# A change to a kernel

A Trainium2 kernel in Tile. Each change is traced through the code before it is run; then its result is given, and at the end why.

## The inputs

From the reference program:

~~~python
D_MODEL = 1024
BATCH = 1
SEQ = 1024
DEPTH = 1
DEC_BATCH = 8
DEC_SEQ = 8
PAST_LEN = 8192
PAGE_SIZE = 128
EPS = 1e-6
POOL_WINDOWS = (2, 4, 8, 16)
N_POOL_GROUPS = len(POOL_WINDOWS)
D_POOL = D_MODEL // 2
POOL_GROUP = D_POOL // N_POOL_GROUPS
POOL_BUF = max(POOL_WINDOWS) - 1
SSM_EXPAND = 2
D_INNER = SSM_EXPAND * D_MODEL
HEAD_DIM = 64
N_HEADS = D_INNER // HEAD_DIM
N_BC_GROUPS = 4
HEADS_PER_GROUP = N_HEADS // N_BC_GROUPS
D_STATE = 128
CONV_W = 4
D_XBC = D_INNER + 2 * N_BC_GROUPS * D_STATE
CHUNK = 128
N_BRANCH = 2
SPLITS = (D_POOL, 2 * D_POOL, 2 * D_POOL + D_INNER, 2 * D_POOL + D_INNER + D_XBC,
          2 * D_POOL + D_INNER + D_XBC + N_HEADS)
IN_COLS = 2 * D_POOL + D_INNER + D_XBC + N_HEADS + N_BRANCH * D_MODEL
kernel_name = "pool_ssd_gated_hybrid_step"
_drawn_inputs = setup_inputs
def setup_inputs(seed: int = 0) -> dict:
    key = jax.random.key(seed)
    ks = jax.random.split(key, 24)
    nrm = lambda k, shape, s: jax.random.normal(k, shape, jnp.float32) * s
    dt0 = jnp.exp(jax.random.uniform(ks[13], (DEPTH, N_HEADS), jnp.float32, np.log(1e-3), np.log(1e-1)))
    return {
        "x_prompt": nrm(ks[0], (BATCH, SEQ, D_MODEL), 1.0),
        "x_sample": nrm(ks[1], (DEC_BATCH, DEC_SEQ, D_MODEL), 1.0),
        "state_pool": nrm(ks[2], (DEPTH, DEC_BATCH, POOL_BUF, D_POOL), 1.0),
        "state_conv": nrm(ks[3], (DEPTH, DEC_BATCH, CONV_W - 1, D_XBC), 1.0),
        "state_ssm": nrm(ks[4], (DEPTH, DEC_BATCH, N_HEADS, HEAD_DIM, D_STATE), 0.5),
        "c_prompt": nrm(ks[5], (BATCH, D_MODEL), 1.0),
        "c_sample": nrm(ks[6], (DEC_BATCH, D_MODEL), 1.0),
        "w_ada": nrm(ks[7], (DEPTH, D_MODEL, 3 * D_MODEL), 0.5 * D_MODEL ** -0.5),
        "b_ada": nrm(ks[8], (DEPTH, 3 * D_MODEL), 0.02),
        "norm_g": 1.0 + nrm(ks[9], (DEPTH, D_MODEL), 0.05),
        "w_in": nrm(ks[10], (DEPTH, D_MODEL, IN_COLS), D_MODEL ** -0.5),
        "conv_w": nrm(ks[11], (DEPTH, CONV_W, D_XBC), CONV_W ** -0.5),
        "conv_b": nrm(ks[12], (DEPTH, D_XBC), 0.02),
        "dt_bias": dt0 + jnp.log(-jnp.expm1(-dt0)),
        "a_log": jnp.log(jax.random.uniform(ks[14], (DEPTH, N_HEADS), jnp.float32, 1.0, 16.0)),
        "d_skip": 1.0 + nrm(ks[15], (DEPTH, N_HEADS), 0.1),
        "ssm_norm_g": 1.0 + nrm(ks[16], (DEPTH, D_INNER), 0.05),
        "pool_w": nrm(ks[17], (DEPTH, N_POOL_GROUPS, POOL_GROUP, POOL_GROUP), POOL_GROUP ** -0.5),
        "pool_scale": 1.0 + nrm(ks[18], (DEPTH, D_POOL), 0.1),
        "w_pool_out": nrm(ks[19], (DEPTH, D_POOL, D_MODEL), D_POOL ** -0.5),
        "w_ssm_out": nrm(ks[20], (DEPTH, D_INNER, D_MODEL), D_INNER ** -0.5),
        "w_o": nrm(ks[21], (DEPTH, D_MODEL, D_MODEL), D_MODEL ** -0.5),
        "final_g": 1.0 + nrm(ks[22], (D_MODEL,), 0.05),
    }
def setup_inputs(seed=0):
    import zlib
    import numpy as np
    out = dict(_drawn_inputs(seed))
    spreads = {}
    factors = {'d_skip': 8.0, 'ssm_norm_g': 7.011, 'pool_scale': 5.987}
    for name, (base, spread) in spreads.items():
        noise = np.random.default_rng([zlib.crc32(name.encode()), seed]).standard_normal(out[name].shape)
        drawn = base * np.exp(spread * noise) if base else spread * noise
        out[name] = __import__('jax').numpy.asarray(drawn.astype(out[name].dtype))
    for name, factor in factors.items():
        out[name] = (out[name] * factor).astype(out[name].dtype)
    return out
~~~

## The kernel

This version passes the check below. Parts that the changes do not touch are left out, as marked.

~~~python
from contextlib import ExitStack
import concourse.bass as bass
import concourse.tile as tile
from concourse import mybir
from concourse.masks import make_identity
from concourse._compat import with_exitstack
F32 = mybir.dt.float32
F32R = mybir.dt.float32r
AF = mybir.ActivationFunctionType
ALU = mybir.AluOpType
PSUM = bass.MemoryType.PSUM
DRAM = bass.MemoryType.DRAM
PRI = 0
PRIO = 2000
PW = (1,)
RAW = 3
# ... lines 17 to 24 left out
P = 128
D = 1024
KT = D // P
SEQ = 1024
NB = 8
NS = 64
T = SEQ + NS
DI = 2048
NH = 32
NG = 4
DP = 512
DX = 3072
CH = 128
NC = SEQ // CH
# ... lines 39 to 42 left out
GB = ((0, 384), (384, 352), (736, 352))
WINS = (2, 4, 8, 16)
HF, SB = T // 2, T // 4
FAR = 1e30
# ... lines 47 to 53 left out
):
    nc = tc.nc
    uid = [0]
    def nm(s):
        uid[0] += 1
        return f"{s}_{uid[0]}"
    cp = ctx.enter_context(tc.tile_pool(name="cp", bufs=1))
    wp = ctx.enter_context(tc.tile_pool(name="wp", bufs=3))
# ... lines 62 to 66 left out
    def open_(name, bufs, side="left"):
# ... lines 68 to 71 left out
        for _ in range(n):
# ... lines 73 to 75 left out
    right = tc.tile_pool(name="tf", bufs=1, side="right", reuse_waits="tile")
    tfp = right.__enter__()
    def H(shape=(P, T), dt=F32R):
        return hp.tile(list(shape), dt, tag="H", name=nm("H"))
    def PB():
        return psB.tile([P, 512], F32, tag="ps", name=nm("ps"))
    def PA():
        return psA.tile([P, 512], F32, tag="mm", name=nm("mm"))
    def const(shape, name, dt=F32):
        return cp.tile(shape, dt, tag=name, name=name)
    load = nc.sync.dma_start
    store_ = nc.scalar.dma_start
    mm = nc.tensor.matmul
    act = nc.scalar.activation
    V = nc.vector
    ident = const([P, P], "ident")
# ... lines 92 to 95 left out
    nc.gpsimd.affine_select(blk, blk, [[8, NB]], ALU.is_ge, 0.0, base=7, channel_multiplier=-1)
# ... lines 97 to 124 left out
    def split(raw, ncols=P):
        hi = wp.tile([P, 4, P], F32R, tag="whi", name=nm("whi"), bufs=4)
        lo = wp.tile([P, 4, P], F32R, tag="wlo", name=nm("wlo"), bufs=4)
# ... lines 128 to 130 left out
    def raw_(shape=(P, 4, P)):
        return wp.tile(list(shape), F32, tag="raw", name=nm("raw"), bufs=RAW)
    def prep(src, nk, gain=None):
# ... lines 134 to 164 left out
        px = PB()
# ... lines 166 to 177 left out
        for half in range(2):
# ... lines 179 to 181 left out
    tf = [None] * KT
    def x0_turn(k, after=None):
# ... lines 184 to 186 left out
        tf[k] = tfp.tile([P, T], F32, tag="tf", name=nm("tf"), bufs=8)
# ... lines 188 to 196 left out
        for half in range(2):
# ... lines 198 to 208 left out
    for half in range(2):
# ... lines 210 to 221 left out
    def h_group(g3):
# ... lines 223 to 228 left out
        for k in range(KT):
# ... lines 230 to 235 left out
            hi = hh_[k][:, o:o + w]
# ... lines 237 to 253 left out
                    low(k - LAG)
            else:
                low(k)
        if g3 == 0:
            for k in range(KT - LAG, KT):
# ... lines 259 to 264 stand in the diff
                hi, lo = w[k // 4]
                a, b = hi[:, k % 4, :], lo[:, k % 4, :]
                mm(ps[:, :n], a, rh[k][:, o:o + n], start=(k == 0), stop=False)
                mm(ps[:, :n], a, rl[k][:, o:o + n], start=False, stop=False)
# ... lines 269 to 274 stand in the diff
    def late_loads():
        va = sm.tile([120, P], F32, tag="stc", name="va")
        load(va[0:96, :], conv_w[0].rearrange("k (m p) -> (k m) p", p=P))
        load(va[96:120, :], conv_b[0].rearrange("(m p) -> m p", p=P))
        V.memset(dtb, 0.0)
# ... lines 280 to 289 left out
    def dram(name, shape):
        return dr.tile(list(shape), F32, tag=name, name=name)
    acs_d, E_d, dts_d = dram("acs_d", [NH, T]), dram("E_d", [NH, T]), dram("dts_d", [P, T])
    gs_d = [dram(f"gs{m}", [P, T]) for m in range(8)]
    gp_d = [dram(f"gp{m}", [P, T]) for m in range(8)]
    m1_d = [dram(f"m1{m}", [P, T]) for m in range(8)]
# ... lines 296 to 301 stand in the diff
        return lambda k, s: (hh_[4 * j + k][:, sl(s)], hl_[4 * j + k][:, sl(s)])
    def s_part(lst):
        return lambda k, s: (lst[k][:, 0, SB * s:SB * s + SB], lst[k][:, 1, SB * s:SB * s + SB])
    def combine():
        L_, R_ = slice(0, HF), slice(HF, T)
# ... lines 307 to 309 left out
        def part(lst, k, src, gps=False):
            lst[k] = hp.tile([P, 2, HF], F32R, tag="H", name=nm("S"))
            parts(src, lst[k][:, 0], lst[k][:, 1], gps)
        for k in range(4):
            a, b = tf[k], tf[k + 4]
            V.tensor_tensor(b[:, R_], a[:, R_], b[:, R_], ALU.add)
            V.tensor_tensor(a[:, R_], a[:, L_], a[:, R_], ALU.subtract)
# ... lines 317 to 323 stand in the diff
            part(S1, k, b[:, R_])
        for k in range(4):
            parts(tf[k + 4][:, L_], hh_[k][:, R_], hl_[k][:, R_], True)
    def pair_w(c0, c1):
        def run():
            with tc.high_priority(PRI):
                raws = []
                for j in range(2):
                    r = pa.tile([P, 4, 2, P], F32, tag="rawA", name=nm("rawA"), bufs=3)
                    rows_ = w_in[0, j * 512:(j + 1) * 512]
                    if c1 == c0 + P:
                        load(r, rows_[:, c0:c0 + 2 * P].rearrange("(k p) (t c) -> p k t c", p=P, c=P))
                    else:
                        for t, c in enumerate((c0, c1)):
                            load(r[:, :, t], rows_[:, c:c + P].rearrange("(k p) c -> p k c", p=P))
                    raws.append(r)
                b11, b12, b21, b22 = raws[0][:, :, 0], raws[0][:, :, 1], raws[1][:, :, 0], raws[1][:, :, 1]
                def diff(eng, x, y):
                    t = raw_()
                    eng.tensor_tensor(t, x, y, ALU.subtract)
                    return t
                w = [split(b11)]
                t1 = diff(V, b12, b11)
                t2 = diff(V, b22, t1)
                w.append(split(t2))
# ... lines 349 to 357 stand in the diff
                mm(p, hi, ah, start=(k == 0), stop=False)
                mm(p, hi, al, start=False, stop=False)
                mm(p, lo, ah, start=False, stop=(k == 3))
            with tc.high_priority(PRI):
                use(s, p)
    def strassen(w, d0, d1):
        def tmp(tag):
            return pa.tile([P, 2, SB], F32, tag=tag, name=nm(tag))
        def add(x, y):
# ... lines 367 to 385 left out
    def pair(c0, c1, f0, f1):
        def run(w):
            its = [f0, f1]
            strassen(w, *[next(it) for it in its])
            for it in its:
                for _ in it:
                    pass
        return (pair_w(c0, c1), run)
    def to_dram(func, dst):
        def done(o, n, comb, buf):
            s = (o % HF) // SB
            comb(buf[:, s])
            act(buf[:, s], buf[:, s], func)
            if s:
                store_(dst[:, o + n - HF:o + n], buf.rearrange("p s n -> p (s n)"))
        yield done
    def dt_w():
        raw = [raw_() for _ in range(2)]
# ... lines 404 to 430 left out
        def done(o, n, comb, buf):
            e = min(o + n, SEQ) - o
            comb(up[:, 15 + o:15 + o + e], 0, e)
            if e < n:
                comb(us[:, :, 15:23], e, n, lambda t: t.rearrange("p (b t) -> p b t", t=8))
# ... lines 436 to 476 left out
    def zp_unit(gi):
        sz = GA([P, T])
        def done(o, n, comb, buf):
            comb(sz[:, o:o + n])
            act(sz[:, o:o + n], sz[:, o:o + n], AF.Silu)
# ... lines 482 to 484 left out
    def first_unit(w):
        tags = iter(("s1", "u2", "u3", "c2", "s1", "u2"))
        def sink(dst):
            def done(o, n, ps):
                buf = pa.tile([P, HF], F32, tag=next(tags), name=nm("g0"))
                act(buf[:, :n], ps[:, :n], AF.Sigmoid)
                store_(dst[:, o:o + n], buf[:, :n])
# ... lines 492 to 498 left out
    CW_ = SEQ + 3 + 11 * NB
    def conv_unit(mc, dst):
        rp = GA([P, CW_ + 8])
# ... lines 502 to 508 left out
        def done(o, n, comb, buf):
            e = min(o + n, SEQ) - o
            comb(rp[:, 3 + o:3 + o + e], 0, e)
            if e < n:
                comb(seg[:, :, 3:11], e, n, lambda t: t.rearrange("p (b t) -> p b t", t=8))
# ... lines 514 to 518 left out
        nc.tensor.transpose(ps[:27, :P], t27, ident)
        o27 = sm.tile([27, P], F32, tag="o27", name=nm("o27"))
        act(o27, ps[:27, :P], AF.Copy)
        store_(new_conv_p[0, 0, :, mc * P:(mc + 1) * P], o27[0:3])
# ... lines 523 to 529 stand in the diff
        s64 = sm.tile([P, NB, 8], F32, tag="rsm", name=nm("s64"))
        act(d[:, :SEQ], d[:, :SEQ], AF.Silu)
        act(s64, d[:, SEQ + 3:CW_].rearrange("p (b t) -> p b t", t=11)[:, :, 0:8], AF.Silu)
        store_(dst[:, :SEQ], d[:, :SEQ])
        store_(dst[:, SEQ:], s64.rearrange("p b t -> p (b t)"))
    def dt_end():
        nc.gpsimd.memset(mask, 1.0)
        nc.gpsimd.affine_select(mask, mask, [[1, P]], ALU.is_ge, 0.0, base=0, channel_multiplier=-1)
        nc.gpsimd.memset(maskS, 1.0)
        nc.gpsimd.affine_select(maskS, maskS, [[8, NB], [1, 8]], ALU.is_ge, 0.0, base=0, channel_multiplier=-1)
# ... lines 540 to 543 left out
        F = 9 * NH
        s0 = sp.tile([P, 8 * P], F32, tag="dec", name="s0", bufs=2)
        s1 = sp.tile([P, NS], F32, tag="bt", name="s1", bufs=2)
        load(s0, dts_d[:, :SEQ])
        load(s1, dts_d[:, SEQ:])
        def tmp(tag, bufs):
            return sp.tile([P, 512], F32, tag=tag, name=nm(tag), bufs=bufs)[:, :F]
        x = tmp("xd", 2)
        for c0 in (0, 4, 8):
# ... lines 553 to 555 left out
            cs = range(c0, min(c0 + 4, 9))
            for c in cs:
                n = P if c < 8 else NS
                nc.tensor.transpose(ps[:n, (c - c0) * P:(c - c0 + 1) * P], s0[:, c * P:c * P + n] if c < 8 else s1, ident)
# ... lines 560 to 566 stand in the diff
        V.tensor_scalar(q, e, 2.0, None, ALU.add)
        V.reciprocal(q, q)
        V.tensor_tensor(e, e, q, ALU.mult)
        V.tensor_tensor(s2, e, e, ALU.mult)
# ... lines 571 to 586 left out
        pt = PB()
        mm(pt[:, :256], ones, a[:, :256], start=True, stop=True)
        mm(pt[:NS, 256:F], blkS, a[:NS, 256:F], start=True, stop=True)
        ac = acT.rearrange("p c h -> p (c h)")
        wd = wdT.rearrange("p c h -> p (c h)")
        for n, f in ((P, slice(0, 256)), (NS, slice(256, F))):
# ... lines 593 to 603 stand in the diff
        V.tensor_copy(wd3.rearrange("p a h -> p (a h)"), ps[:96, :2 * NH])
        act(Elb.rearrange("p c h -> p (c h)"), pt[:, :256], AF.Exp, scale=-1.0)
        for c0 in range(0, 9, 4):
            cs = range(c0, min(c0 + 4, 9))
            n = sum(P if c < 8 else NS for c in cs)
            ps = PB()
            for c in cs:
                m = P if c < 8 else NS
                nc.tensor.transpose(ps[:NH, (c - c0) * P:(c - c0) * P + m], acT[:m, c, :], ident[:m, :m])
# ... lines 613 to 621 stand in the diff
        m = 4 * g + 2 * i
        return pair(cc(m), cc(m + 1), conv_unit(m, xbc_d[g][:, 2 * i]), conv_unit(m + 1, xbc_d[g][:, 2 * i + 1]))
    def bcpair(g):
        return pair(cc(16 + g), cc(20 + g), conv_unit(16 + g, xbc_d[g][:, 4]), conv_unit(20 + g, xbc_d[g][:, 5]))
# ... lines 626 to 631 left out
    gpairs += [gpair(C_G + D + m * P, AF.Sigmoid, gs_d[m:m + 2]) for m in range(2, 8, 2)]
    light = zpairs + gpairs
    heavy = [upair(3)]
    for g in range(NG):
# ... lines 636 to 642 stand in the diff
        nxt = 0
        done_w = 0
        for i, (pf, run) in enumerate(units):
            if pf is not None:
                while nxt < len(widx) and nxt <= done_w + ahead:
                    pend[widx[nxt]] = units[widx[nxt]][0]()
                    nxt += 1
                done_w += 1
                run(pend.pop(i))
            else:
                run(None)
    def plain(f):
        return (None, lambda w: f())
    def weave(main, side):
        out, j = [], 0
        for i, u in enumerate(main):
            out.append(u)
            e = (i + 1) * len(side) // len(main)
            out += side[j:e]
            j = e
        return out
    def to_conv():
        nonlocal right
        right.__exit__(None, None, None)
        right = tc.tile_pool(name="ga", bufs=1, side="right", reuse_waits="tile")
        gas.append(right.__enter__())
    def to_ssd():
        nonlocal right, sp, mask, maskS, blkS, dtT, acT, wdT, wd3, blk3, Elb
        right.__exit__(None, None, None)
        right = tc.tile_pool(name="sp", bufs=2, side="right", reuse_waits="tile")
        sp = right.__enter__()
        def one(shape, name):
            return sp.tile(shape, F32, tag=name, name=name, bufs=1)
        mask, maskS, blkS = one([P, P], "mask"), one([NS, NB, 8], "maskS"), one([NS, NS], "blkS")
        dtT, acT, wdT = one([P, 9, NH], "dtT"), one([P, 9, NH], "acT"), one([P, 9, NH], "wdT")
        wd3, blk3, Elb = one([96, 2, NH], "wd3"), one([96, 4], "blk3"), one([P, NC, NH], "Elb")
        with tc.high_priority(PRIO):
            dt_end()
    sp = mask = maskS = blkS = dtT = acT = wdT = wd3 = blk3 = Elb = None
    h_group(0)
    x_norm(1)
    x_norm(2)
# ... lines 685 to 692 stand in the diff
    yp4 = open_("yp4", 4)
    ck = open_("ck", 1)
    def G(shape=(P, T), dt=F32):
        return gp.tile(list(shape), dt, tag="G", name=nm("G"))
    def R(shape=(P, T), dt=F32):
        return gp.tile(list(shape), dt, tag="R", name=nm("R"), bufs=2)
    def Y4(dt=F32R):
        return yp4.tile([P, 4, T], dt, tag="Y", name=nm("Y"))
    sq_acc = gp.tile([P, T], F32, tag="sq", name="sq_acc", bufs=1)
    acc = [None] * 8
    yh, yl = [None] * NG, [None] * NG
# ... lines 704 to 707 left out
    def gate_w(i):
        half, kk = divmod(i, 2)
        out = []
        for r in range(4):
            tag = ("raw", "raw", "whi", "wlo")[r]
            raw = wp.tile([P, 512], F32, tag=tag, name=nm("gw"), bufs=RAW if r < 2 else 4)
# ... lines 714 to 717 left out
    def gate_part(i):
        half, kk = divmod(i, 2)
        def run(w):
            if kk == 0:
                pg[0] = PB()
            for r in range(4):
                mm(pg[0][32 * r:32 * r + 32, :], scT[:, 4 * kk + r, :], w[r], start=(kk == 0), stop=(kk == 1))
            if kk:
                if half == 0:
                    g4.append(G([P, D]))
# ... lines 728 to 733 stand in the diff
        load(bg, b_ada[0, 2 * D:3 * D].partition_broadcast(NB + 1))
        for r in range(4):
            store_(gate_r[r], g4[0][32 * r:32 * r + NB + 1, :])
            gr = G([NB + 1, D])
# ... lines 738 to 740 left out
    def p_split():
        ph, pl = Y4(), Y4()
        for gi in range(4):
            y = R()
            load(y, yp_d[gi])
            act(ph[:, gi], y, AF.Copy)
            V.tensor_tensor(pl[:, gi], y, ph[:, gi].bitcast(F32), ALU.subtract)
        ph_.extend(ph[:, gi] for gi in range(4))
        pl_.extend(pl[:, gi] for gi in range(4))
    ph_, pl_ = [], []
    def P_unit(m):
        def run(w):
            sg = R()
# ... lines 754 to 926 stand in the diff
            acc[m] = G()
            def done(o, n, ps, a=acc[m]):
                act(a[:, o:o + n], ps[:, :n], AF.Copy)
        else:
# ... lines 931 to 951 stand in the diff
    def M(shape=(P, T), dt=F32):
        return mp.tile(list(shape), dt, tag="m", name=nm("m"))
    rstd = sq_acc
    for o, n in BLK:
# ... lines 956 to 964 left out
    def wo_prep(k, mem):
        if k < 4:
            hi, lo = w4[0][:, k, :D], w4[1][:, k, :D]
        else:
            hi, lo = mem((P, D), F32R), mem((P, D), F32R)
        for half in range(2):
            c = slice(half * 512, half * 512 + 512)
# ... lines 972 to 978 stand in the diff
        act(sh[:, 0:NS], acc[k][:, SEQ:], AF.Copy)
        V.tensor_tensor(sh[:, NS:P], acc[k][:, SEQ:], sh[:, 0:NS].bitcast(F32), ALU.subtract)
        def sample_mm():
            for part in wo[k]:
# ... lines 983 to 986 left out
        hi, lo = mem((P, SEQ), F32R), mem((P, SEQ), F32R)
# ... lines 988 to 991 left out
    def m_done(m):
        r = R()
        load(r, gs_d[m])
        nc.gpsimd.tensor_tensor(r, r, rstd, ALU.mult)
        mt = M()
        load(mt, m1_d[m])
        a = acc[m]
# ... lines 999 to 1011 stand in the diff
                m_split(m, M if m < 4 else G)
            if m < 6:
                with tc.high_priority(PRIO):
                    samples[m]()
        return (pf, run)
    run_units([tail_unit(m) for m in range(8)])
    y4 = [Y4(), Y4()]
    slots = [y[:, q] for y in y4 for q in range(4)]
    def late(shape, dt=F32R):
# ... lines 1021 to 1027 left out
        return wp.tile([P, 512], F32, tag=tag, name=nm("half"), bufs=4)
# ... lines 1029 to 1036 left out
    for half in range(2):
# ... lines 1038 to 1047 left out
        for half in range(2):
# ... lines 1049 to 1053 left out
        for half in range(2):
# ... lines 1055 to 1057 left out
        act(xs_, gsm, AF.Square, accum_out=sso[:, 8:9])
# ... lines 1059 to 1064 left out
        for half in range(2):
            store_(ysr[:, half * 512:half * 512 + 512], gsm[64 * half:64 * half + 64])
    sample = sample_rows()
    for i in range(8):
# ... lines 1069 to 1076 left out
            q, s3 = gp.tile([P, T], F32, tag="sq", name="q", bufs=1)[:, :D], const([P, 4], "s3")
        rl = sso[:, i:i + 1]
# ... lines 1079 to 1116 left out
def kernel(**inputs):
# ... lines 1118 to 1122 left out
    for name in _INS:
        a = _np.ascontiguousarray(inputs[name])
        arrays[f"in_{name}"] = a
        args.append(nc.dram_tensor(f"in_{name}", a.shape, mybir.dt.from_np(a.dtype), kind="ExternalInput").ap())
    for i, (shape, dtype) in enumerate(_OUTS):
        dt = mybir.dt.from_np(_np.dtype(dtype))
        args.append(nc.dram_tensor(f"out_{i}", shape, dt, kind="ExternalOutput").ap())
# ... lines 1130 to 1133 left out
~~~

## The check

Each version is built for the chip and then run in the instruction-level simulator with its race detector on. The run must end, and the outputs must be finite and agree with the reference within bounds. A version can fail by a data race, a semaphore race, a deadlock, NaN or inf, wrong values, a read of memory that it has not written, or a refusal by the build. The simulator fills memory that was never written with NaN and refuses most reads of bytes that still belong to an earlier tile. Tile gives a tile its slot at its first write; tiles of one tag take their slots in the order in which the code first writes them, while other ready work may be reordered; a deadlock over slots is found when the kernel is built.

## Change 1, to the kernel above

~~~diff
--- before.py
+++ after.py
@@ -259,6 +259,9 @@
                 hl_[k] = H()
                 low(k)
     def gemm(w, rh, rl, nk, done, blocks=GB):
+        for _ in gemm_(w, rh, rl, nk, done, blocks):
+            pass
+    def gemm_(w, rh, rl, nk, done, blocks=GB):
         for o, n in blocks:
             ps = PA()
             for k in range(nk):
@@ -269,6 +272,7 @@
                 mm(ps[:, :n], b, rh[k][:, o:o + n], start=False, stop=(k == nk - 1))
             with tc.high_priority(PRI):
                 done(o, n, ps)
+            yield
     dtb = const([P, 2], "dtb")
     Dv = const([P, 16], "Dv")
     cvT = pa.tile([P, 120], F32, tag="cvT", name="cvT")
@@ -296,6 +300,7 @@
     yp_d = [dram(f"yp{m}", [P, T]) for m in range(4)]
     z_d = [dram(f"z{g}", [P, 4, T]) for g in range(NG)]
     xbc_d = [dram(f"xbc{g}", [P, 6, T]) for g in range(NG)]
+    ys_d = [dram(f"ys{g}", [P, 4, NS]) for g in range(NG)]
     S2, S1, S3 = [None] * 4, [None] * 4, [None] * 4
     def a_part(i, j):
         sl = lambda s: slice(HF * i + SB * s, HF * i + SB * s + SB)
@@ -317,7 +322,7 @@
             V.tensor_tensor(a[:, L_], b[:, R_], a[:, L_], ALU.subtract)
             part(S2, k, a[:, L_])
         for k in range(4):
-            part(S3, k, tf[k][:, R_], True)
+            part(S3, k, tf[k][:, R_])
         for k in range(4):
             a, b = tf[k], tf[k + 4]
             V.tensor_tensor(b[:, L_], b[:, L_], a[:, L_], ALU.subtract)
@@ -349,9 +354,11 @@
                 w += [split(diff(nc.gpsimd, b22, b12)), split(t1), split(b21), split(diff(nc.gpsimd, t2, b21)), split(b22)]
             return w
         return run
+    turn = [0]
     def product(w, A, use):
         for s in range(2):
-            p = PA()[:, :SB]
+            turn[0] ^= 1
+            p = (PA if turn[0] else PB)()[:, :SB]
             for k in range(4):
                 hi, lo = w[0][:, k], w[1][:, k]
                 ah, al = A(k, s)
@@ -523,7 +530,7 @@
         store_(new_conv_s[0, :, :, mc * P:(mc + 1) * P], o27[3:27])
         n = CW_ - 3
         d = GA([P, CW_])
-        V.tensor_scalar(d[:, :n], rp[:, 0:n], cvT[:, mc:mc + 1], cvT[:, 96 + mc:97 + mc], ALU.mult, ALU.add)
+        act(d[:, :n], rp[:, 0:n], AF.Identity, scale=cvT[:, mc:mc + 1], bias=cvT[:, 96 + mc:97 + mc])
         for k in range(1, 4):
             V.scalar_tensor_tensor(d[:, :n], rp[:, k:k + n], cvT[:, 24 * k + mc:24 * k + mc + 1], d[:, :n],
                                    ALU.mult, ALU.add)
@@ -560,7 +567,7 @@
             V.tensor_reduce(x[:, c0 * NH:(c0 + len(cs)) * NH].rearrange("p (c h) -> p c h", h=NH),
                             ps[:, :len(cs) * P].rearrange("p (c r h) -> p c h r", r=4, h=NH),
                             axis=mybir.AxisListType.X, op=ALU.add)
-        r, e, q, s2, p = tmp("xd", 2), tmp("xw", 1), tmp("h0", 2), tmp("h0", 2), tmp("hT", 1)
+        r, e, q, s2, p = tmp("xd", 2), tmp("xw", 1), tmp("h0", 3), tmp("h0", 3), tmp("hT", 1)
         V.tensor_scalar(r, x, 0.0, None, ALU.max)
         act(e, x, AF.Abs)
         e_ins = act(e, e, AF.Exp, scale=-1.0)
@@ -593,11 +600,11 @@
             V.tensor_copy(ac[:n, f], pa_[:n, f])
             V.tensor_tensor(wd[:n, f], pt[:n, f], ac[:n, f], ALU.subtract)
             act(wd[:n, f], wd[:n, f], AF.Exp, scale=-1.0)
+            V.tensor_tensor(wd[:n, f], wd[:n, f], dt[:n, f], ALU.mult)
         sel3 = sp.tile([NS, 2, 3, 32], F32, tag="hst", name="sel3", bufs=2)
         for hf in range(2):
             nc.gpsimd.tensor_copy(sel3[:, hf], ident[:NS, 32 * hf:32 * hf + 32].unsqueeze(1).to_broadcast([NS, 3, 32]))
-        wdt = tmp("yt", 1)[:NS, :NH]
-        V.tensor_tensor(wdt, wdT[:NS, 8, :], dtT[:NS, 8, :], ALU.mult)
+        wdt = wdT[:NS, 8, :]
         ps = PB()
         for hf in range(2):
             mm(ps[:96, hf * NH:(hf + 1) * NH], sel3[:, hf].rearrange("p r i -> p (r i)"), wdt, start=True, stop=True)
@@ -613,9 +620,134 @@
             at = sp.tile([P, 512], F32, tag="xd", name=nm("at"), bufs=2)[:NH]
             V.tensor_copy(at[:, :n], ps[:NH, :n])
             store_(acs_d[:, c0 * P:c0 * P + n], at[:, :n])
-            E = sp.tile([P, 512], F32, tag="h0", name=nm("E"), bufs=2)[:NH]
+            E = sp.tile([P, 512], F32, tag="h0", name=nm("E"), bufs=3)[:NH]
             act(E[:, :n], at[:, :n], AF.Exp, scale=-1.0)
             store_(E_d[:, c0 * P:c0 * P + n], E[:, :n])
+    SSTEPS = 12
+    def decays(dec, g, c):
+        S = P if c < NC else NS
+        load(dec, acs_d[8 * g:8 * g + 8, c * P:c * P + S].partition_broadcast(S))
+        if c < NC:
+            nc.gpsimd.affine_select(dec, dec, [[0, 8], [1, P]], ALU.is_ge, FAR, base=0, channel_multiplier=-1)
+        else:
+            dS = dec.rearrange("p h (b i) -> p h b i", i=8)
+            nc.gpsimd.affine_select(dS, dS, [[0, 8], [8, NB], [1, 8]], ALU.is_ge, FAR, base=0, channel_multiplier=-1)
+            nc.gpsimd.affine_select(dS, dS, [[0, 8], [-8, NB], [0, 8]], ALU.is_ge, FAR, base=0, channel_multiplier=1)
+        for h in range(8):
+            act(dec[:, h], dec[:, h], AF.Exp, bias=acT[:S, c, 8 * g + h:8 * g + h + 1], scale=-1.0)
+    def load_E(E2, g, c):
+        S = P if c < NC else NS
+        for hh in range(2):
+            load(E2[64 * hh:64 * hh + 64],
+                 E_d[8 * g:8 * g + 8, c * P:c * P + S].rearrange("(q h) t -> h q t", h=2)[hh].partition_broadcast(64))
+    def inner(xd, dec, S):
+        pi = PB()
+        for h in range(8):
+            q, hh = divmod(h, 2)
+            mm(pi[64 * hh:64 * hh + 64, q * S:(q + 1) * S], xd[:S, h, :], dec[:S, h], start=True, stop=True)
+        return pi[:, :4 * S].rearrange("p (q i) -> p q i", i=S)
+    def spt(shape, tag, bufs, dt=F32):
+        return sp.tile(list(shape), dt, tag=tag, name=nm(tag), bufs=bufs)
+    def ssd_samples(g):
+        S = NS
+        xb = spt([P, 6, NS], "hst", 2)
+        load(xb, xbc_d[g][:, :, SEQ:])
+        Bf, Cf = xb[:, 4], xb[:, 5]
+        E2 = spt([P, 4, NS], "hst", 2)
+        load_E(E2, g, NC)
+        dec = spt([P, 8, P], "dec", 2)[:NS, :, :NS]
+        decays(dec, g, NC)
+        h0s = {}
+        def h0_load(j):
+            hf, q = divmod(j, 4)
+            h0 = spt([P, 4, P], "h0", 3)
+            load(h0, state_ssm[0, 4 * hf:4 * hf + 4, 8 * g + 2 * q:8 * g + 2 * q + 2].rearrange("b h p n -> (h p) b n"))
+            h0s[j] = h0
+        h0_load(0)
+        yield
+        px = PB()
+        for q in range(4):
+            nc.tensor.transpose(px[:S, q * P:(q + 1) * P], xb[:, q], ident)
+        pc = PB()
+        mm(pc[:S, :S], Bf, Cf, start=True, stop=True)
+        xd = spt([P, 8, 64], "xd", 2)
+        V.tensor_tensor(xd[:S], px[:S].rearrange("p (h d) -> p h d", d=64),
+                        dtT[:S, NC, 8 * g:8 * g + 8].unsqueeze(2).to_broadcast([S, 8, 64]), ALU.mult)
+        V.tensor_tensor(dec, dec, pc[:S, :S].unsqueeze(1).to_broadcast([S, 8, S]), ALU.mult)
+        h0_load(1)
+        yield
+        t = spt([P, 4, P], "xd", 2)[:, :, :NS]
+        for q in range(4):
+            act(t[:, q], xb[:, q], AF.Copy, scale=Dv[:, 4 * g + q:4 * g + q + 1])
+        V.tensor_tensor(t, inner(xd, dec, S), t, ALU.add)
+        for hf in range(2):
+            rep = spt([P, 5, 2, 3, 16], "yt", 1).rearrange("p q a r i -> p q (a r i)").rearrange(
+                "p q (r i) -> p q r i", i=32)
+            nc.gpsimd.tensor_copy(rep, xb[:, 0:5, 32 * hf:32 * hf + 32].unsqueeze(2).to_broadcast([P, 5, 3, 32]))
+            px = PB()
+            for q in range(4):
+                nc.tensor.transpose(px[:96, q * P:(q + 1) * P], rep[:, q].rearrange("p r i -> p (r i)"), ident)
+            pb = PB()
+            nc.tensor.transpose(pb[:96, :P], rep[:, 4].rearrange("p r i -> p (r i)"), ident)
+            xs = spt([P, 8, 64], "xw", 1)
+            V.tensor_tensor(xs[:96], px[:96].rearrange("p (h d) -> p h d", d=64),
+                            wd3[:, hf, 8 * g:8 * g + 8].unsqueeze(2).to_broadcast([96, 8, 64]), ALU.mult)
+            xh = spt([P, 512], "dec", 2, F32R)
+            xsf = xs.rearrange("p h d -> p (h d)")
+            act(xh[:96], xsf[:96], AF.Copy)
+            V.tensor_tensor(xh[64:96], xsf[64:96], xh[64:96].bitcast(F32), ALU.subtract)
+            bx = spt([P, P], "bt", 2, F32R)
+            act(bx[:96], pb[:96, :P], AF.Copy)
+            V.tensor_tensor(bx[32:64], pb[32:64, :P], bx[32:64].bitcast(F32), ALU.subtract)
+            Bb = spt([P, 4, P], "dec", 2, F32R)
+            V.tensor_tensor(Bb[:96], bx[:96].bitcast(F32).unsqueeze(1).to_broadcast([96, 4, P]),
+                            blk3.unsqueeze(2).to_broadcast([96, 4, P]), ALU.mult)
+            cz = spt([P, 4, 32], "cz", 2)
+            V.memset(cz, 0.0)
+            V.tensor_copy(cz[:, :, 0:8], Cf[:, 32 * hf:32 * hf + 32].rearrange("p (b i) -> p b i", i=8))
+            po = None
+            hts = {}
+            for q in range(5):
+                if q < 4:
+                    j = 4 * hf + q
+                    if j + 2 < 8:
+                        h0_load(j + 2)
+                    pt = PB()
+                    for b in range(4):
+                        nc.tensor.transpose(pt[:, b * P:(b + 1) * P], h0s[j][:, b, :], ident)
+                    hts[q] = spt([P, 512], ("hT", "yt")[q % 2], 1)
+                    act(hts[q], pt, AF.Copy)
+                if q > 0:
+                    r = q - 1
+                    h0 = h0s.pop(4 * hf + r)
+                    if po is None:
+                        po = PB()
+                    for b in range(4):
+                        mm(po[32 * b:32 * b + 32, r * P:(r + 1) * P], cz[:, b, :], hts[r][:, b * P:(b + 1) * P],
+                           start=True, stop=True)
+                    pu = PB()
+                    mm(pu, xh[:96, r * P:(r + 1) * P], Bb[:96].rearrange("p b n -> p (b n)"), start=True, stop=True)
+                    for b in range(4):
+                        cc_ = 32 * hf + 8 * b + 7
+                        V.scalar_tensor_tensor(h0[:, b, :], h0[:, b, :], E2[:, r, cc_:cc_ + 1],
+                                               pu[:, b * P:(b + 1) * P], ALU.mult, ALU.add)
+                    store_(new_ssm_s[0, 4 * hf:4 * hf + 4, 8 * g + 2 * r:8 * g + 2 * r + 2]
+                           .rearrange("b h p n -> (h p) b n"), h0)
+                if q < 4:
+                    yield
+            yo = spt([P, 512], "hT", 1)
+            act(yo, po, AF.Copy)
+            pn = PB()
+            for q in range(4):
+                nc.tensor.transpose(pn[:, q * P:(q + 1) * P], yo[:, q * P:(q + 1) * P], ident)
+            tn = spt([P, 4, P], "yt", 1)[:, :, :32]
+            V.tensor_tensor(tn.rearrange("p q (b i) -> p q b i", i=8),
+                            pn.rearrange("p (q b i) -> p q b i", q=4, i=32)[:, :, :, 0:8],
+                            E2[:, :, 32 * hf:32 * hf + 32].rearrange("p q (b i) -> p q b i", i=8), ALU.mult)
+            th = t[:, :, 32 * hf:32 * hf + 32]
+            V.tensor_tensor(th, th, tn, ALU.add)
+            yield
+        store_(ys_d[g], t)
     def cc(m):
         return C_X + m * P
     def xpair(g, i):
@@ -636,7 +768,7 @@
         heavy += [xpair(g, 0), xpair(g, 1), bcpair(g)]
         if g < 3:
             heavy.append(upair(2 - g))
-    LAST = 3
+    LAST = 6
     def run_units(units, ahead=1):
         pend = {}
         widx = [i for i, u in enumerate(units) if u[0] is not None]
@@ -685,8 +817,9 @@
     units = [(lambda: w_first, first_unit), plain(late_loads), (dt_w, dt_unit), plain(combine), plain(to_conv), light[0]]
     units.append(plain(lambda: load(new_pool_s[0, :, 0:7, :], state_pool[0, :, 8:15, :])))
     units += weave(heavy, light[1:-LAST])
-    units.append(plain(to_ssd))
-    units += light[-LAST:]
+    units += [plain(to_ssd), light[-LAST]]
+    units += weave(light[1 - LAST:], [plain(lambda it=it: next(it, None)) for it in
+                                      [it for g in range(NG) for it in [ssd_samples(g)] * SSTEPS]])
     run_units(units)
     close(2)
     gp = open_("gp", 8)
@@ -728,6 +861,7 @@
                 act(g4[0][:, half * 512:half * 512 + 512], pg[0], AF.Copy)
                 if half:
                     gate_end()
+            yield
         return (lambda: gate_w(i), run)
     def gate_end():
         bg = G([NB + 1, D])
@@ -754,173 +888,99 @@
             load(sg, gp_d[m])
             def done(o, n, ps):
                 V.tensor_tensor(sg[:, o:o + n], ps[:, :n], sg[:, o:o + n], ALU.mult)
-            gemm(w, ph_, pl_, 4, done)
+            yield from gemm_(w, ph_, pl_, 4, done)
             store_(m1_d[m], sg)
         return (lambda: prep(w_pool_out[0, :, m * P:(m + 1) * P], 4), run)
     hst = [None] * NG
-    def ckt(shape, tag, bufs=1, dt=F32):
-        return ck.tile(list(shape), dt, tag=tag, name=nm(tag), bufs=bufs)
-    def ssd_chunk(g, c):
-        S = P if c < NC else NS
+    def ckt(shape, tag, bufs=2):
+        return ck.tile(list(shape), F32, tag=tag, name=nm(tag), bufs=bufs)
+    def finish(g, o, S, v, sz):
+        V.tensor_tensor(v, v, sz, ALU.mult)
+        act(sz, v, AF.Square)
+        nc.gpsimd.tensor_tensor(sz[:, 0:2], sz[:, 0:2], sz[:, 2:4], ALU.add)
+        sa = sq_acc[:, o:o + S]
+        if g == 0:
+            nc.gpsimd.tensor_tensor(sa, sz[:, 0], sz[:, 1], ALU.add)
+        else:
+            nc.gpsimd.tensor_tensor(sz[:, 0], sz[:, 0], sz[:, 1], ALU.add)
+            nc.gpsimd.tensor_tensor(sa, sa, sz[:, 0], ALU.add)
+        yhc = yh[g][:, :, o:o + S]
+        act(yhc, v, AF.Copy)
+        nc.gpsimd.tensor_tensor(yl[g][:, :, o:o + S], v, yhc.bitcast(F32), ALU.subtract)
+    def sample_end(g):
+        sz = ckt([P, 4, P], "sz")[:, :, :NS]
+        load(sz, z_d[g][:, :, SEQ:])
+        v = ckt([P, 4, P], "v")[:, :, :NS]
+        load(v, ys_d[g])
+        finish(g, SEQ, NS, v, sz)
+    def chunk(g, c):
         o = c * P
-        xb = ckt([P, 6, P], "xb", 2)
-        load(xb[:, :, :S], xbc_d[g][:, :, o:o + S])
-        Bf, Cf = xb[:, 4, :S], xb[:, 5, :S]
-        dec = sp.tile([P, 8, P], F32, tag="dec", name=nm("dec"))
-        load(dec[:S, :, :S], acs_d[8 * g:8 * g + 8, o:o + S].partition_broadcast(S))
-        if c < NC:
-            nc.gpsimd.affine_select(dec, dec, [[0, 8], [1, P]], ALU.is_ge, FAR, base=0, channel_multiplier=-1)
-        else:
-            dS = dec[:S, :, :S].rearrange("p h (b i) -> p h b i", i=8)
-            nc.gpsimd.affine_select(dS, dS, [[0, 8], [8, NB], [1, 8]], ALU.is_ge, FAR, base=0, channel_multiplier=-1)
-            nc.gpsimd.affine_select(dS, dS, [[0, 8], [-8, NB], [0, 8]], ALU.is_ge, FAR, base=0, channel_multiplier=1)
+        xb = ckt([P, 6, P], "xb")
+        load(xb, xbc_d[g][:, :, o:o + P])
+        Bf, Cf = xb[:, 4], xb[:, 5]
+        dec = spt([P, 8, P], "dec", 2)
+        decays(dec, g, c)
         if c > 0:
-            E2 = ckt([P, 4, P], "E2", 2)
-            for hh in range(2):
-                load(E2[64 * hh:64 * hh + 64, :, :S],
-                     E_d[8 * g:8 * g + 8, o:o + S].rearrange("(q h) t -> h q t", h=2)[hh].partition_broadcast(64))
-        sz = ckt([P, 4, P], "sz", 2)
-        load(sz[:, :, :S], z_d[g][:, :, o:o + S])
+            E2 = ckt([P, 4, P], "E2")
+            load_E(E2, g, c)
+        sz = ckt([P, 4, P], "sz")
+        load(sz, z_d[g][:, :, o:o + P])
+        yield
         px = PB()
         for q in range(4):
-            nc.tensor.transpose(px[:S, q * P:(q + 1) * P], xb[:, q, :S], ident)
-        pxv = px[:S].rearrange("p (h d) -> p h d", d=64)
-        xd = sp.tile([P, 8, 64], F32, tag="xd", name=nm("xd"))
-        V.tensor_tensor(xd[:S], pxv, dtT[:S, c, 8 * g:8 * g + 8].unsqueeze(2).to_broadcast([S, 8, 64]), ALU.mult)
+            nc.tensor.transpose(px[:, q * P:(q + 1) * P], xb[:, q], ident)
+        pbc = PB()
+        nc.tensor.transpose(pbc[:, :P], Bf, ident)
+        mm(pbc[:, P:2 * P], Bf, Cf, start=True, stop=True)
+        pxv = px.rearrange("p (h d) -> p h d", d=64)
+        heads = slice(8 * g, 8 * g + 8)
+        xd = spt([P, 8, 64], "xd", 2)
+        V.tensor_tensor(xd, pxv, dtT[:, c, heads].unsqueeze(2).to_broadcast([P, 8, 64]), ALU.mult)
+        xw = spt([P, 8, 64], "xw", 1)
+        V.tensor_tensor(xw, pxv, wdT[:, c, heads].unsqueeze(2).to_broadcast([P, 8, 64]), ALU.mult)
+        V.tensor_tensor(dec, dec, pbc[:, P:2 * P].unsqueeze(1).to_broadcast([P, 8, P]), ALU.mult)
+        bt = spt([P, P], "bt", 2)
+        act(bt, pbc[:, :P], AF.Copy)
         xD = ckt([P, 4, P], "xD")
         for q in range(4):
-            act(xD[:, q, :S], xb[:, q, :S], AF.Copy, scale=Dv[:, 4 * g + q:4 * g + q + 1])
-        if c < NC:
-            xw = sp.tile([P, 8, 64], F32, tag="xw", name=nm("xw"), bufs=1)
-            nc.gpsimd.tensor_tensor(xw, xd, wdT[:, c, 8 * g:8 * g + 8].unsqueeze(2).to_broadcast([P, 8, 64]), ALU.mult)
-            pb = PB()
-            nc.tensor.transpose(pb[:S, :P], Bf, ident)
-            bt = sp.tile([P, P], F32, tag="bt", name=nm("bt"), bufs=2)
-            act(bt, pb[:, :P], AF.Copy)
-        pc = PB()
-        mm(pc[:S, :S], Bf, Cf, start=True, stop=True)
-        for h in range(8):
-            act(dec[:S, h, :S], dec[:S, h, :S], AF.Exp, bias=acT[:S, c, 8 * g + h:8 * g + h + 1], scale=-1.0)
-        V.tensor_tensor(dec[:S, :, :S], dec[:S, :, :S], pc[:S, :S].unsqueeze(1).to_broadcast([S, 8, S]), ALU.mult)
-        pi = PB()
-        for h in range(8):
-            q, hh = divmod(h, 2)
-            mm(pi[64 * hh:64 * hh + 64, q * S:(q + 1) * S], xd[:S, h, :], dec[:S, h, :S], start=True, stop=True)
-        if c == NC:
-            t = sp.tile([P, 4, P], F32, tag="xd", name=nm("yt"))
-            rep = R([P, 5, 2, 3, 32])
-            for q in range(5):
-                nc.gpsimd.tensor_copy(rep[:, q], xb[:, q, :S].rearrange("p (a i) -> p a i", i=32)
-                                      .unsqueeze(2).to_broadcast([P, 2, 3, 32]))
-            for hf in range(2):
-                px = PB()
-                for q in range(4):
-                    nc.tensor.transpose(px[:96, q * P:(q + 1) * P], rep[:, q, hf].rearrange("p a i -> p (a i)"), ident)
-                pb = PB()
-                nc.tensor.transpose(pb[:96, :P], rep[:, 4, hf].rearrange("p a i -> p (a i)"), ident)
-                xs = sp.tile([P, 8, 64], F32, tag="xw", name=nm("xs"), bufs=1)
-                V.tensor_tensor(xs[:96], px[:96].rearrange("p (h d) -> p h d", d=64),
-                                wd3[:, hf, 8 * g:8 * g + 8].unsqueeze(2).to_broadcast([96, 8, 64]), ALU.mult)
-                xh = sp.tile([P, 512], F32R, tag="yt", name=nm("xh"), bufs=1)
-                xsf = xs.rearrange("p h d -> p (h d)")
-                act(xh[:96], xsf[:96], AF.Copy)
-                V.tensor_tensor(xh[64:96], xsf[64:96], xh[64:96].bitcast(F32), ALU.subtract)
-                bx = sp.tile([P, P], F32R, tag="bt", name=nm("bx"), bufs=2)
-                act(bx[:96], pb[:96, :P], AF.Copy)
-                V.tensor_tensor(bx[32:64], pb[32:64, :P], bx[32:64].bitcast(F32), ALU.subtract)
-                Bb = sp.tile([P, 4, P], F32R, tag="dec", name=nm("Bb"))
-                V.tensor_tensor(Bb[:96], bx[:96].bitcast(F32).unsqueeze(1).to_broadcast([96, 4, P]),
-                                blk3.unsqueeze(2).to_broadcast([96, 4, P]), ALU.mult)
-                cz = ckt([P, 4, 32], "cz", 2)
-                V.memset(cz, 0.0)
-                V.tensor_copy(cz[:, :, 0:8], Cf[:, 32 * hf:32 * hf + 32].rearrange("p (b i) -> p b i", i=8))
-                for q in range(4):
-                    if q % 2 == 0:
-                        yield
-                    if q == 0:
-                        po = PB()
-                    h0 = sp.tile([P, 4, P], F32, tag="h0", name=nm("h0"), bufs=2)
-                    sl = (slice(4 * hf, 4 * hf + 4), slice(8 * g + 2 * q, 8 * g + 2 * q + 2))
-                    load(h0, state_ssm[0, sl[0], sl[1]].rearrange("b h p n -> (h p) b n"))
-                    pt = PB()
-                    for b in range(4):
-                        nc.tensor.transpose(pt[:, b * P:(b + 1) * P], h0[:, b, :], ident)
-                    hT = sp.tile([P, 512], F32, tag="hT", name=nm("hT"), bufs=1)
-                    act(hT, pt, AF.Copy)
-                    for b in range(4):
-                        mm(po[32 * b:32 * b + 32, q * P:(q + 1) * P], cz[:, b, :], hT[:, b * P:(b + 1) * P],
-                           start=True, stop=True)
-                    pu = PB()
-                    mm(pu, xh[:96, q * P:(q + 1) * P], Bb[:96].rearrange("p b n -> p (b n)"), start=True, stop=True)
-                    for b in range(4):
-                        cc_ = 32 * hf + 8 * b + 7
-                        V.scalar_tensor_tensor(h0[:, b, :], h0[:, b, :], E2[:, q, cc_:cc_ + 1],
-                                               pu[:, b * P:(b + 1) * P], ALU.mult, ALU.add)
-                    store_(new_ssm_s[0, sl[0], sl[1]].rearrange("b h p n -> (h p) b n"), h0)
-                yo = sp.tile([P, 512], F32, tag="hT", name=nm("yo"), bufs=1)
-                act(yo, po, AF.Copy)
-                pn = PB()
-                for q in range(4):
-                    nc.tensor.transpose(pn[:, q * P:(q + 1) * P], yo[:, q * P:(q + 1) * P], ident)
-                for q in range(4):
-                    cs = slice(32 * hf, 32 * hf + 32)
-                    V.tensor_tensor(t[:, q, cs].rearrange("p (b i) -> p b i", i=8),
-                                    pn[:, q * P:(q + 1) * P].rearrange("p (b i) -> p b i", i=32)[:, :, 0:8],
-                                    E2[:, q, cs].rearrange("p (b i) -> p b i", i=8), ALU.mult)
-        elif c > 0:
+            act(xD[:, q], xb[:, q], AF.Copy, scale=Dv[:, 4 * g + q:4 * g + q + 1])
+        yield
+        if c == 0:
+            yh[g], yl[g] = Y4(), Y4()
+        pu = PB()
+        mm(pu, bt, xw.rearrange("p h d -> p (h d)"), start=True, stop=True)
+        if c > 0:
             pn = PB()
             for q in range(4):
-                mm(pn[:, q * S:(q + 1) * S], hst[g][:, q * P:(q + 1) * P], Cf, start=True, stop=True)
-            t = sp.tile([P, 4, P], F32, tag="yt", name=nm("yt"), bufs=1)
-            V.tensor_tensor(t, pn.rearrange("p (q i) -> p q i", i=S), E2, ALU.mult)
-        v = ckt([P, 4, P], "v", 2)[:, :, :S]
+                mm(pn[:, q * P:(q + 1) * P], hst[g][:, q * P:(q + 1) * P], Cf, start=True, stop=True)
+        pi = inner(xd, dec, P)
+        hn = spt([P, 512], "hst", 2)
+        if c == 0:
+            act(hn, pu, AF.Copy)
+        else:
+            nc.gpsimd.tensor_tensor(hn.rearrange("p (h d) -> p h d", d=64), hst[g].rearrange("p (h d) -> p h d", d=64),
+                                    Elb[:, c, heads].unsqueeze(2).to_broadcast([P, 8, 64]), ALU.mult)
+            V.tensor_tensor(hn, hn, pu, ALU.add)
+        hst[g] = hn
+        v = ckt([P, 4, P], "v")
         if c > 0:
-            V.tensor_tensor(t[:, :, :S], t[:, :, :S], xD[:, :, :S], ALU.add)
-        V.tensor_tensor(v, pi[:, :4 * S].rearrange("p (q i) -> p q i", i=S), (t if c > 0 else xD)[:, :, :S], ALU.add)
-        V.tensor_tensor(v, v, sz[:, :, :S], ALU.mult)
-        sq = sz[:, :, :S]
-        act(sq, v, AF.Square)
-        nc.gpsimd.tensor_tensor(sq[:, 0:2], sq[:, 0:2], sq[:, 2:4], ALU.add)
-        sa = sq_acc[:, o:o + S]
-        if g == 0:
-            nc.gpsimd.tensor_tensor(sa, sq[:, 0], sq[:, 1], ALU.add)
-        else:
-            nc.gpsimd.tensor_tensor(sq[:, 0], sq[:, 0], sq[:, 1], ALU.add)
-            nc.gpsimd.tensor_tensor(sa, sa, sq[:, 0], ALU.add)
-        yhc = yh[g][:, :, o:o + S]
-        act(yhc, v, AF.Copy)
-        V.tensor_tensor(yl[g][:, :, o:o + S], v, yhc.bitcast(F32), ALU.subtract)
-        if c < NC:
-            pu = PB()
-            mm(pu, bt, xw.rearrange("p h d -> p (h d)"), start=True, stop=True)
-            hn = sp.tile([P, 512], F32, tag="hst", name=nm("hst"))
-            if c == 0:
-                act(hn, pu, AF.Copy)
-            else:
-                nc.gpsimd.tensor_tensor(hn.rearrange("p (h d) -> p h d", d=64), hst[g].rearrange("p (h d) -> p h d", d=64),
-                                Elb[:, c, 8 * g:8 * g + 8].unsqueeze(2).to_broadcast([P, 8, 64]), ALU.mult)
-                V.tensor_tensor(hn, hn, pu, ALU.add)
-            hst[g] = hn
-            if c == NC - 1:
-                pt = PB()
-                for q in range(4):
-                    nc.tensor.transpose(pt[:, q * P:(q + 1) * P], hn[:, q * P:(q + 1) * P], ident)
-                fo = sp.tile([P, 4, P], F32, tag="h0", name=nm("fo"), bufs=2)
-                act(fo, pt.rearrange("p (q n) -> p q n", n=P), AF.Copy)
-                store_(new_ssm_p[0, 0, 8 * g:8 * g + 8].rearrange("(q h) p n -> (h p) q n", h=2), fo)
-    def ssd_list(g):
-        def start():
-            yh[g], yl[g] = Y4(), Y4()
-        l = [plain(start)]
-        for c in (0, 1, 2, 3, 8, 4, 5, 6, 7):
-            it = ssd_chunk(g, c)
-            l += [plain(lambda it=it: next(it, None))] * (5 if c == NC else 1)
-        return l
+            t = spt([P, 4, P], "yt", 1)
+            V.tensor_tensor(t, pn.rearrange("p (q i) -> p q i", i=P), E2, ALU.mult)
+            V.tensor_tensor(xD, xD, t, ALU.add)
+        V.tensor_tensor(v, pi, xD, ALU.add)
+        finish(g, o, P, v, sz)
+        if c == NC - 1:
+            pt = PB()
+            for q in range(4):
+                nc.tensor.transpose(pt[:, q * P:(q + 1) * P], hn[:, q * P:(q + 1) * P], ident)
+            fo = spt([P, 4, P], "h0", 3)
+            act(fo, pt.rearrange("p (q n) -> p q n", n=P), AF.Copy)
+            store_(new_ssm_p[0, 0, 8 * g:8 * g + 8].rearrange("(q h) p n -> (h p) q n", h=2), fo)
     def S_unit(g, m, done):
         def run(w):
             rh = [yh[g][:, q] for q in range(4)]
             rl = [yl[g][:, q] for q in range(4)]
-            gemm(w, rh, rl, 4, done(m))
+            yield from gemm_(w, rh, rl, 4, done(m))
         return (lambda: prep(w_ssm_out[0, g * 512:(g + 1) * 512, m * P:(m + 1) * P], 4, vT[:, 24 + 4 * g:28 + 4 * g]), run)
     def s_done(m):
         if acc[m] is None:
@@ -931,21 +991,51 @@
             def done(o, n, ps, a=acc[m]):
                 V.tensor_tensor(a[:, o:o + n], ps[:, :n], a[:, o:o + n], ALU.add)
         return done
-    HOLD = 2
-    main = []
+    prods = []
     for m in range(8):
-        main.append(P_unit(m))
+        prods.append(P_unit(m))
         if m % 2:
-            main.append(gate_part(m // 2))
-    units = [plain(p_split)]
-    held = []
-    for g in range(NG):
-        k = len(main) - HOLD
-        units += held + weave(main[:k], ssd_list(g))
-        held = main[k:]
-        main = [S_unit(g, m, s_done) for m in range(8)]
-    units += held
-    run_units(units)
+            prods.append(gate_part(m // 2))
+    for g in range(NG - 1):
+        prods += [S_unit(g, m, s_done) for m in range(8)]
+    made = 0
+    left = iter(())
+    def pieces():
+        ws = {}
+        nxt = 0
+        for i, (pf, run) in enumerate(prods):
+            while nxt < len(prods) and nxt <= i + 1:
+                ws[nxt] = prods[nxt][0]()
+                nxt += 1
+            yield from run(ws.pop(i))
+    pc_ = pieces()
+    HOLD = 2.0
+    steps = [(0, 0), (8 + HOLD, 28), (16 + HOLD, 52), (24 + HOLD, 76), (32 + HOLD, 100)]
+    def products(t):
+        nonlocal made
+        for (t0, n0), (t1, n1) in zip(steps, steps[1:]):
+            if t0 <= t <= t1:
+                due = n0 + (n1 - n0) * (t - t0) / (t1 - t0)
+        while made < due:
+            next(pc_, None)
+            made += 1
+    p_split()
+    seq = [chunk(g, c) for g in range(NG) for c in range(NC)]
+    next(seq[0])
+    next(seq[1])
+    next(seq[0])
+    for i in range(len(seq)):
+        next(seq[i], None)
+        if i % NC == 3:
+            sample_end(i // NC)
+        if i + 2 < len(seq):
+            next(seq[i + 2])
+        products(i + 0.4)
+        if i + 1 < len(seq):
+            next(seq[i + 1])
+        products(i + 1.0)
+    for _ in pc_:
+        pass
     close(1)
     right.__exit__(None, None, None)
     mp = ctx.enter_context(tc.tile_pool(name="mp", bufs=14, side="right", reuse_waits="tile"))
@@ -972,7 +1062,7 @@
             raw = raw_([P, 512])
             load(raw, w_o[0, k * P:(k + 1) * P, c])
             act(hi[:, c], raw, AF.Copy)
-            (nc.gpsimd if half in PW else V).tensor_tensor(lo[:, c], raw, hi[:, c].bitcast(F32), ALU.subtract)
+            nc.gpsimd.tensor_tensor(lo[:, c], raw, hi[:, c].bitcast(F32), ALU.subtract)
         wo[k] = (hi, lo)
     def m_split(k, mem):
         sh = sm.tile([P, P], F32R, tag="stc", name=nm("sh"))
@@ -999,13 +1089,18 @@
         def done(o, n, ps):
             s = slice(o, o + n)
             V.tensor_tensor(a[:, s], ps[:, :n], a[:, s], ALU.add)
+            if m < 7:
+                s = slice(0, T)
+                if o + n < T:
+                    return
             V.tensor_tensor(a[:, s], a[:, s], r[:, s], ALU.mult)
             V.tensor_tensor(a[:, s], a[:, s], mt[:, s], ALU.add)
         return done
     def tail_unit(m):
         pf, run_ = S_unit(3, m, m_done)
         def run(w):
-            run_(w)
+            for _ in run_(w):
+                pass
             if m < 6:
                 wo_prep(m, M)
             if m < 7:
~~~

### Trace

1. The hunks in diff order.
   - `gemm` becomes a drain of `gemm_`, a generator that yields once per block.
   - `ys_d`: four new DRAM tiles of `[P, 4, NS]`.
   - `S3`: `part` moves off gpsimd.
   - `product`: alternates `PA` and `PB`.
   - `conv_unit`: the first tap moves to ScalarE.
   - `dt_end`: tag `h0` goes to 3 bufs, `wd` is multiplied by `dt`, and `wdt` becomes a view of `wdT`.
   - New `decays`, `load_E`, `inner`, `spt` and the generator `ssd_samples`, using tags `hst`, `dec`, `h0`, `xd`, `yt`, `xw`, `bt`, `cz`, `hT`.
   - `LAST` becomes 6, and the sample steps are woven in with `SSTEPS = 12`.
   - `gate_part` and `P_unit` become generators.
   - `ssd_chunk` becomes `finish`, `sample_end` and `chunk`. `S_unit` becomes a generator.
   - The main loop becomes `pieces`, `products` and `seq`.
   - `wo_prep` subtracts on gpsimd, `m_done` multiplies over the whole row for m < 7, and `tail_unit` drains its generator.

2. Does any caller of the new generators fail to run the body? `gemm` does `for _ in gemm_(...)`. `tail_unit` does `for _ in run_(w)`. `P_unit`, `gate_part` and `S_unit` are drained by `yield from run(ws.pop(i))`. Work after the last yield, such as `store_(m1_d[m], sg)`, runs on the resume that enters the next unit, and for the last unit in `for _ in pc_`. These drains are complete.

3. `product` takes 272 columns (SB = 1088/4) of a 512-column fp32 tile, either `PA` or `PB`. It opens with `start=(k == 0)` and closes with `stop=(k == 3)`, one group per tile. The consumer `use(s, p)` sees a PSUM tile of the same width. This closes at that shape.

4. `act(d[:, :n], rp[:, 0:n], AF.Identity, scale=..., bias=...)` has two `[P, 1]` operands, and the Trainium skill states that ACTIVATE computes func(scale * in + bias) with per-partition pointers. `cvT` is the same source that VectorE used. The formula is unchanged.

5. `wdt = wdT[:NS, 8, :]` previously was `wdT * dtT`. The new line `V.tensor_tensor(wd[:n, f], wd[:n, f], dt[:n, f], ALU.mult)` puts dt into every column, including columns 256 to 288 of rows 0 to 63, which are chunk 8. The old `chunk` used `xd * wdT` with xd already holding dt; the new one uses `pxv * wdT`. The factor appears once in each version. The definition of `dt` is left out.

6. How often is `ssd_samples` resumed, and how often must it be? Yields, counted in the code:
   - one after `h0_load(0)`: total 1;
   - one after `h0_load(1)`: total 2;
   - for hf = 0, `for q in range(5)` with `if q < 4: yield`: q = 0, 1, 2, 3 give 4, and q = 4 gives none: total 6;
   - the `yield` after `V.tensor_tensor(th, th, tn, ALU.add)`, inside the hf loop: total 7;
   - for hf = 1, the same 5: total 12.
   
   After the hf loop, at function level, stands `store_(ys_d[g], t)`. The first `next` runs to yield 1, the twelfth to yield 12. The store needs a thirteenth resume.

7. Is there a thirteenth? The list is `for g in range(NG) for it in [ssd_samples(g)] * SSTEPS`, with `SSTEPS = 12`. The multiplied list holds one generator object twelve times, so 48 plain units in all, 12 per generator. `weave(light[1 - LAST:], side)` has a main of 5 units; at i = 4 the bound e is 5 * 48 // 5 = 48, so all 48 run and none is added. No printed line refers to these generator objects elsewhere. An abandoned generator is closed at its yield, and the statement after it is not executed. Thus `store_(ys_d[g], t)` is issued for no g.

8. Who else writes `ys_d`? Its printed uses are the definition, this store, and `load(v, ys_d[g])` in `sample_end`. The name is new, and the omitted regions were part of the version before it existed. The load runs at i % NC == 3, that is i = 3, 11, 19 and 27, once per group. All four DRAM tiles are therefore read with no writer at all. The result flows on: `V.tensor_tensor(v, v, sz, ALU.mult)`, then `sq_acc[:, SEQ:]` and `yh[g][:, :, SEQ:]`. This does not depend on scheduling.

9. Could the step count be meant to include the loop end some other way, as `next(it, None)` tolerates exhaustion? The default only suppresses StopIteration; it does not run further code. The old code, for comparison, gave its chunk 8 generator 5 calls for 4 yields (two per hf), one more than the yields. The new count equals the yields. The finding stands.

10. Slots in `yp4` (4 bufs): `ph`, `pl`, `yh[0]`, `yl[0]` fill them. `yh[1]` is first written at i = 8 by `act(yhc, v, AF.Copy)`, when `products(8.0)` has issued 23 pieces (due 28 * 8 / 10 = 22.4). The last block of P6 and all of P7 still read `ph` later in code order. Is that a cycle? Those matmuls use `PA`, already split weights and `R`, none of which waits on chunk 8. Ready work may be reordered past the stalled write, so `ph` can be released. No cycle follows from the printed lines.

11. The piece counts: 8 * 3 + 4 = 28, then 24 for each of three groups, giving 52, 76 and 100, which match `steps`. S(0) starts only after t = 10, when chunks 0 to 7 and the sample end of group 0 have been issued. Its reads of `yh[0]` cover written columns, though the last 64 derive from the unwritten `ys_d`.

12. Tags within a sample group: `hst` holds `xb` and `E2` for the whole group, two slots. `h0` keeps up to three in flight (j, j+1, j+2), and `h0_load(j + 2)` comes after j - 1 was popped and stored, so a third buffer suffices. `hT` and `yt` alternate, and `hts[r]` is consumed before `hts[r + 2]` is needed. `rep` is 5*2*3*16 = 480 floats and fits the 512 of `yt`. No stall found.

13. `m_done` for m < 7 returns until `o + n` equals 1088, at the last block (736 + 352), then applies `r` and `mt` over `slice(0, T)` after all three adds. m = 7 stays per block. This closes. In `wo_prep`, gpsimd reads only SBUF operands.

14. Weighing: the one certain fault is the store behind the twelfth yield, never reached, so `ys_d[0]` to `ys_d[3]` have no writer and `load(v, ys_d[g])` in `sample_end` reads them. The reading access is met before any NaN could reach an output, so the forecast is a read of memory never written; NaN in the outputs is the second choice if the DRAM read itself is let through.

Verdict before the run: it reads memory that it has not written, or goes out of bounds (chance of passing: 3 in 100).

### Result

The version produced NaN or inf.

~~~text
NonfiniteError: ys0_384 has 32768 nan elements, 100%
~~~

## Trying a fix

Steps 6 to 8 found this fault. `ys0` is `ys_d[0]`, and 32768 is its 128 * 4 * 64 elements, all unwritten. `SSTEPS = 12` set it off; a thirteenth resume per group must reach `store_(ys_d[g], t)`, without changing the generator.

~~~diff
--- before.py
+++ after.py
@@ -624,5 +624,5 @@
             act(E[:, :n], at[:, :n], AF.Exp, scale=-1.0)
             store_(E_d[:, c0 * P:c0 * P + n], E[:, :n])
-    SSTEPS = 12
+    SSTEPS = 13
     def decays(dec, g, c):
         S = P if c < NC else NS
~~~

The thirteenth resume issues the store for every group before the next group starts. `weave` gets 52 side units and its last bound is 5 * 52 // 5 = 52, so none is dropped. Each `t` now keeps its `xd` slot until its store ends, but that store waits for nothing later. The remaining risk is a fault in the sample arithmetic or the later chunks that the NaN hid; passing is much the likelier outcome. Chance of passing: 90 in 100.

The patched version passed the check.

The patch cures the fault: each `ys_d[g]` is now written before `sample_end` loads it. The run found no second fault behind it, on the inputs of the check; the patched version was not run on a chip. It keeps the whole change, and only `t` holds its `xd` slot longer.

## Why change 1 failed

The deciding rule is Python's, read from the code: a generator resumed exactly as often as it yields stops at its last yield, and the default in `next(it, None)` hides nothing but exhaustion. Before the change the count was safe, with five calls for the four yields of chunk 8.

A chip would be harmed too, since no instruction writes those bytes and the sample rows would be built from whatever DRAM holds (not run).

The trace in hindsight. Steps 6 to 8 decide the case and hold. Step 14 expected the read itself to be reported first; the message instead reports NaN in the tile that is read.

Step 12 is false in "`h0_load(j + 2)` comes after j - 1 was popped and stored". In the code the load at q precedes `h0s.pop(4 * hf + r)` in the same trip. For q = 1 to 3 with hf = 0, and q = 1 with hf = 1, four `h0` tiles are named for 3 buffers and the load must wait. The wait ends, because the last uses of the oldest tile need nothing from the new one. The patched version has the same order and built.

Steps 3 and 5 rested on the left-out consumer `use` and definition of `dt`; step 10 rested on reordering. The pass settles those doubts for the check.

To carry over. When a generator's tail statement is driven by a fixed count of resumes, count the yields that run before it and require at least one more resume than that, because code after the last yield is otherwise silently skipped.
